# A change to a kernel

A Trainium2 kernel in raw Bass. Each change is traced through the code before it is run; then its result is given, and at the end why.

## The inputs

From the reference program:

~~~python
D_MODEL = 1024
BATCH = 1
SEQ = 256
DEPTH = 2
N_MIXERS = 2
ATTN_Q_HEADS = 16
ATTN_KV_HEADS = 2
ATTN_HEAD_DIM = 64
WINDOW = 128
ATTN_BLOCK = 128
RET_HEADS = 4
RET_QK_DIM = D_MODEL // RET_HEADS
RET_V_DIM = 2 * D_MODEL // RET_HEADS
RET_CHUNK = 128
ROPE_BASE = 10000.0
FFN_DIM = 2816
DEEPNORM_ALPHA = (2.0 * DEPTH) ** 0.25
DEEPNORM_BETA = (8.0 * DEPTH) ** -0.25
LN_EPS = 1e-5
GN_EPS = 1e-6
NEG_INF = -1e30
N_ATTN_LAYERS = (DEPTH + 1) // 2
N_RET_LAYERS = DEPTH // 2
ATTN_QKV_DIM = (ATTN_Q_HEADS + 2 * ATTN_KV_HEADS) * ATTN_HEAD_DIM
RET_PROJ_DIM = 2 * RET_HEADS * RET_QK_DIM + 2 * RET_HEADS * RET_V_DIM
kernel_name = "hybrid_swa_sink_retention_macaron_deepnorm"
_drawn_inputs = setup_inputs
def setup_inputs(seed: int = 0) -> dict:
    key = jax.random.key(seed)
    ks = jax.random.split(key, 14)
    f32 = jnp.float32
    D, F = D_MODEL, FFN_DIM
    nrm = lambda k, shape, s: jax.random.normal(k, shape, f32) * s
    return {
        "x": nrm(ks[0], (BATCH, SEQ, D), 1.0),
        "ln_g": 1.0 + nrm(ks[1], (DEPTH, 3, D), 0.02),
        "ln_b": nrm(ks[2], (DEPTH, 3, D), 0.02),
        "ffn1_w_gate_up": nrm(ks[3], (DEPTH, D, 2 * F), D ** -0.5),
        "ffn1_w_down": nrm(ks[4], (DEPTH, F, D), F ** -0.5 * DEEPNORM_BETA),
        "ffn2_w_gate_up": nrm(ks[5], (DEPTH, D, 2 * F), D ** -0.5),
        "ffn2_w_down": nrm(ks[6], (DEPTH, F, D), F ** -0.5 * DEEPNORM_BETA),
        "attn_w_qkv": nrm(ks[7], (N_ATTN_LAYERS, D, ATTN_QKV_DIM), D ** -0.5),
        "attn_b_qkv": nrm(ks[8], (N_ATTN_LAYERS, ATTN_QKV_DIM), 0.02),
        "attn_sinks": nrm(ks[9], (N_ATTN_LAYERS, ATTN_Q_HEADS), 1.0),
        "attn_w_o": nrm(ks[10], (N_ATTN_LAYERS, ATTN_Q_HEADS * ATTN_HEAD_DIM, D),
                        (ATTN_Q_HEADS * ATTN_HEAD_DIM) ** -0.5 * DEEPNORM_BETA),
        "attn_b_o": nrm(ks[11], (N_ATTN_LAYERS, D), 0.02),
        "ret_w_qkvg": nrm(ks[12], (N_RET_LAYERS, D, RET_PROJ_DIM), D ** -0.5),
        "ret_w_o": nrm(ks[13], (N_RET_LAYERS, RET_HEADS * RET_V_DIM, D),
                       (RET_HEADS * RET_V_DIM) ** -0.5 * DEEPNORM_BETA),
    }
def setup_inputs(seed=0):
    import zlib
    import numpy as np
    out = dict(_drawn_inputs(seed))
    spreads = {}
    factors = {'attn_b_qkv': 7.742, 'attn_sinks': 5.93, 'attn_b_o': 3.71}
    for name, (base, spread) in spreads.items():
        noise = np.random.default_rng([zlib.crc32(name.encode()), seed]).standard_normal(out[name].shape)
        drawn = base * np.exp(spread * noise) if base else spread * noise
        out[name] = __import__('jax').numpy.asarray(drawn.astype(out[name].dtype))
    for name, factor in factors.items():
        out[name] = (out[name] * factor).astype(out[name].dtype)
    return out
~~~

## The kernel

This version passes the check below. Parts that the changes do not touch are left out, as marked.

~~~python
import concourse.bass as bass
from concourse import mybir
from contextlib import ExitStack
P = 128
D = 1024
SEQ = 256
NT = SEQ // P
KD = D // P
FFN = 2816
HC = 256
NCH = FFN // HC
KF = FFN // P
NH, NKV, DH = 16, 2, 64
NB = NH // 2
RH, RQ, RV = 4, 256, 512
SLOT = 2048
RING = 4
BANK = 512
ALPHA = (2.0 * 2) ** 0.25
LN_EPS, GN_EPS = 1e-5, 1e-6
FFN_SLOTS = 2 * NCH + KF // 2
ATT_SLOTS = 1 + 4 + 4
RET_SLOTS = 24 + 8
FFN_BASE = [0, FFN_SLOTS + ATT_SLOTS, 2 * FFN_SLOTS + ATT_SLOTS, 3 * FFN_SLOTS + ATT_SLOTS + RET_SLOTS]
ATT_BASE = FFN_SLOTS
RET_BASE = 3 * FFN_SLOTS + ATT_SLOTS
N_SLOTS = 4 * FFN_SLOTS + ATT_SLOTS + RET_SLOTS
FFN_NORM = [0, 2, 3, 5]
ATT_NORM, RET_NORM = 1, 4
N_NORMS = 6
END_SLOT = [FFN_SLOTS, ATT_BASE + ATT_SLOTS, FFN_BASE[1] + FFN_SLOTS, FFN_BASE[2] + FFN_SLOTS,
            RET_BASE + RET_SLOTS, N_SLOTS]
def trunk(nc, x, weights, norm_rows, norm_cols, att_cols, sinks, att_rows, ident_in, mask_in, rope_in, decay_in, out):
    f32 = mybir.dt.float32
    f32r = mybir.dt.float32r
    ALU = mybir.AluOpType
    ACT = mybir.ActivationFunctionType
    AX = mybir.AxisListType
    ctx = ExitStack()
    with ctx:
        def sb(name, shape, dt=f32, within=ctx):
            return within.enter_context(nc.sbuf_tensor(name, shape, dt))
        def sem(name):
            return ctx.enter_context(nc.semaphore(name))
# ... lines 45 to 47 left out
        xT_hi = sb("xT_hi", [P, KD, SEQ], f32r)
        xT_lo = sb("xT_lo", [P, KD, SEQ], f32r)
        x_nat = sb("x_nat", [P, NT, D])
        z = sb("z", [P, NT, D])
        xT_full = sb("xT_full", [P, KD, P])
        gain_row = sb("gain_row", [P, D])
        bias_row = sb("bias_row", [P, D])
        cols = sb("cols", [P, 2, N_NORMS, KD])
        stats = sb("stats", [P, NT, 2, 6])
        moments = sb("moments", [P, NT, 2])
        rstd = sb("rstd", [P, NT, 1])
        shift = sb("shift", [P, 1])
        eps_pow = sb("eps_pow", [P, 3])
        ident = sb("ident", [P, P])
# ... lines 62 to 64 left out
        def ffn_tensors(f):
            with ExitStack() as r:
                return [sb(f"{n}{f}", s, d, r) for n, s, d in (
                    ("hT_hi", [P, KF, SEQ], f32r), ("hT_lo", [P, KF, SEQ], f32r),
                    ("silu_gate", [P, NT, HC], f32), ("h_nat", [P, NT, HC], f32))]
# ... lines 70 to 107 left out
        ps = [ctx.enter_context(nc.psum_tensor(f"bank{b}", [P, BANK], f32)) for b in range(8)]
        O = [[ps[7], ps[6]], [ps[1], ps[0]]]
        Y = [[ps[4 + 2 * t + n] for n in range(2)] for t in range(NT)]
# ... lines 111 to 114 left out
        x_loaded = [sem(f"x_loaded{t}") for t in range(NT)]
# ... lines 116 to 122 left out
        slots_used = sem("slots_used")
        y_ready = sem("y_ready")
        sums_ready = sem("sums_ready")
        stats_ready = sem("stats_ready")
        var_ready = sem("var_ready")
        rstd_ready = sem("rstd_ready")
        shift_ready = sem("shift_ready")
        xhat_ready = sem("xhat_ready")
        xT_psum = sem("xT_psum")
        xT_a_full = sem("xT_a_full")
        xT_a_hi = sem("xT_a_hi")
        xT_b_full = sem("xT_b_full")
        xT_b_hi = sem("xT_b_hi")
        xT_ready = sem("xT_ready")
        x_scaled = sem("x_scaled")
        xnat_ready = sem("xnat_ready")
        res_ready = sem("res_ready")
        eps_ready = sem("eps_ready")
        silu_ready = sem("silu_ready")
        h_ready = sem("h_ready")
# ... lines 143 to 185 left out
        def used(s):
            return s + 1
        block = ctx.enter_context(nc.Block())
        @block.sync
        def _(sp):
            def load(s, i=0):
                if s >= RING:
                    sp.wait_ge(lo_ready, s - RING + 1 + RING * i)
                sp.dma_start(w_raw[:, s % RING, :], weights[bass.ds((s + RING * i) * P, P), :]).then_inc(raw_loaded[s % RING], 16)
            for k in range(4):
                at = slice(k * BANK, (k + 1) * BANK)
                sp.dma_start(w_raw[:, 0, at], weights[0:P, at]).then_inc(first_raw[k] if k < 3 else raw_loaded[0], 16)
            for s in range(1, RING):
                load(s)
            sp.dma_start(cols[:], norm_cols).then_inc(cols_loaded, 16)
            with sp.Fori(0, N_SLOTS // RING - 1) as i:
                for s in range(RING, 2 * RING):
                    load(s, i)
            for s in range(N_SLOTS // RING * RING, N_SLOTS):
                load(s)
            for t in range(NT):
                for n in range(2):
                    sp.wait_ge(out_ready, 2 * t + n + 1)
                    sp.dma_start(out[t * P:(t + 1) * P, n * BANK:(n + 1) * BANK],
                                 z[:, t, n * BANK:(n + 1) * BANK]).then_inc(out_stored, 16)
            sp.wait_ge(out_stored, 16 * 2 * NT)
        @block.tensor
        def _(pe):
            def three(bank, hi, lo, whi, wlo, start, stop):
                nc.tensor.matmul(bank, hi, whi, start=start, stop=False)
                nc.tensor.matmul(bank, hi, wlo, start=False, stop=False)
                return nc.tensor.matmul(bank, lo, whi, start=False, stop=stop)
            def part(s, t, width, act_hi, act_lo, k, at, banks, start, stop, halves=None):
                tok = slice(t * P, (t + 1) * P)
                for n in halves or range(len(banks)):
                    w = slice(at * width + n * BANK, at * width + min(width, (n + 1) * BANK))
                    done = three(banks[n][:, 0:min(width, BANK)], act_hi[:, k, tok], act_lo[:, k, tok],
                                 w_hi[:, s % RING, w], w_lo[:, s % RING, w], start, stop)
                return done
            def wait_slot(s, i=0):
                pe.wait_ge(lo_ready, s + 1 + RING * i)
            def x_transposes(number, t, src):
                for half in range(2):
                    if number >= NT:
                        pe.wait_ge(xhat_ready, 2 * (number - NT) + half + 1)
                    for k in range(4):
                        f = slice((4 * half + k) * P, (4 * half + k + 1) * P)
                        done = nc.tensor.transpose(Y[t][half][:, k * P:(k + 1) * P], src[:, t, f], ident[:])
                    done.then_inc(xT_psum, 1)
            def norm_number(norm, t):
                return NT * (norm + 1) + t
            def opening(base, spec, norm):
                for t in range(NT):
                    number = norm_number(norm, t)
                    for j, (width, banks, parts) in enumerate(spec):
                        if t == 0 and j == 2:
                            if norm < 0:
                                pe.wait_ge(x_loaded[1], 16)
                            x_transposes(norm_number(norm, 1), 1, x_nat if norm < 0 else z)
                        if t == 0 and base + j > 0:
                            wait_slot(base + j)
                        for k0, first, last in parts:
                            for k in range(4):
                                if (j, k0 + k) in ((0, 0), (0, 2), (0, 4), (1, 4)):
                                    pe.wait_ge(xT_ready, 3 * number + 1 + (k0 + k) // 2)
                                if t == 0 and base + j == 0:
                                    pe.wait_ge(*((first_lo, k + 1) if k < 3 else (lo_ready, 1)))
                                done = part(base + j, t, width, xT_hi, xT_lo, k0 + k, k0 + k - parts[0][0], [banks[t]],
                                            first and k == 0, last and k == 3)
                        if t == 1:
                            done.then_inc(slots_used, 1)
            def closing(base, act_hi, act_lo, k0, norm, parted=None):
                for t in range(NT):
                    if parted:
                        pe.wait_ge(oT_ready, parted + t + 1)
                    for n in range(2):
                        for j in range(2):
# ... lines 263 to 269 left out
                            if t == 1 and n == 1:
                                done.then_inc(slots_used, 1)
                        if (t, n) != (1, 1):
                            done.then_inc(y_ready, 1)
            def output_slot(s, act_hi, act_lo, k0, first, between=None):
                wait_slot(s)
                for t in range(NT):
                    if t and between:
                        between()
                    for k in range(2):
                        done = part(s, t, D, act_hi, act_lo, k0 + k, k, Y[t], first and k == 0, False)
                done.then_inc(slots_used, 1)
# ... lines 282 to 290 left out
            def ffn(f):
                base = FFN_BASE[f]
                hT_hi, hT_lo, _, h_nat = ffn_bufs[f]
                pair = [[ps[0], ps[1]], [ps[2], ps[3]]]
                def h_transposes(c, bank, i=0):
                    pe.wait_ge(h_ready, 2 * (NCH * f + c) + 2 + 4 * i)
                    for b in range(2):
                        for t in range(NT):
                            done = nc.tensor.transpose(bank[:, (2 * b + t) * P:(2 * b + t + 1) * P],
                                                       h_nat[:, t, b * P:(b + 1) * P], ident[:])
                    done.then_inc(hT_psum, 1)
                opening(base, [(BANK, pair[0], [(0, True, False)]), (BANK, pair[0], [(4, False, True)]),
                               (BANK, pair[1], [(0, True, False)])], FFN_NORM[f] - 1)
                half_chunk(base + 3, 1, pair[1])
                h_transposes(0, ps[4])
                with pe.Fori(0, 4) as i:
                    for c in (2, 3):
                        pe.wait_ge(h_ready, 2 * (NCH * f + c - 2) + 2 + 4 * i)
                        half_chunk(base + 2 * c, 0, pair[c % 2], i)
                        h_transposes(c - 1, ps[4 + (c - 1) % 2], i)
                        half_chunk(base + 2 * c + 1, 1, pair[c % 2], i)
                pe.wait_ge(h_ready, 2 * (NCH * f + NCH - 3) + 2)
                half_chunk(base + 2 * NCH - 2, 0, pair[0])
                h_transposes(NCH - 2, ps[5])
                half_chunk(base + 2 * NCH - 1, 1, pair[0])
                down = base + 2 * NCH
                for d in range(NCH - 2):
                    pe.wait_ge(hT_ready, NCH * f + NCH - 1)
                    output_slot(down + d, hT_hi, hT_lo, 2 * d, d == 0)
                    if d == 0:
                        h_transposes(NCH - 1, ps[0])
                pe.wait_ge(hT_ready, NCH * f + NCH)
                closing(down + NCH - 2, hT_hi, hT_lo, 2 * (NCH - 2), FFN_NORM[f])
# ... lines 324 to 328 left out
                def k_transposes():
                    pe.wait_ge(kv_nat, NT)
                    for g in range(NKV):
                        for t in range(NT):
                            done = nc.tensor.transpose(ps[0][:, (2 * g + t) * P:(2 * g + t + 1) * P],
                                                       k_twice[:, t, g, :, :].rearrange("p a b -> p (a b)"), ident[:])
                    done.then_inc(kT_psum, 1)
                def q_transposes(n):
                    pe.wait_ge(q_nat_ready, n + 1)
                    for b in range(4):
                        for t in range(NT):
                            c = (2 * (b % 2) + t) * P
                            done = nc.tensor.transpose(ps[(2, 6)[n] + b // 2][:, c:c + P], q_nat[:, t, b * P:(b + 1) * P], ident[:])
                    done.then_inc(qT_psum, 1)
# ... lines 343 to 429 left out
                def ret_values(h):
                    pe.wait_ge(scT_ready, RH)
                    pe.wait_ge(rv_ready, 2 * h + 2)
                    if h:
                        pe.wait_ge(yn_ready, 2 * h)
                    nc.tensor.matmul(ps[6][:], scT[:, h, 0:P], rv[:, 0, :], start=True, stop=True)
                    nc.tensor.matmul(ps[7][:], scT[:, h, P:2 * P], rv[:, 0, :], start=True, stop=False)
                    nc.tensor.matmul(ps[7][:], scT[:, h, 2 * P:3 * P], rv[:, 1, :], start=False, stop=True).then_inc(ry_psum, 1)
# ... lines 438 to 488 left out
            pe.wait_ge(ident_loaded, 16)
            pe.wait_ge(x_loaded[0], 16)
            x_transposes(0, 0, x_nat)
            ffn(0)
# ... lines 493 to 498 left out
        def _(act):
            def split_hi(s, i=0):
                if s >= N_SLOTS:
                    return
                act.wait_ge(raw_loaded[s % RING], 16 * (s // RING + 1) + 16 * i)
                if s >= RING:
                    act.wait_ge(slots_used, used(s - RING) + RING * i)
                nc.scalar.activation(w_hi[:, s % RING, :], w_raw[:, s % RING, :], ACT.Copy).then_inc(hi_ready, 1)
            def first_slot_hi(k):
                act.wait_ge(first_raw[k] if k < 3 else raw_loaded[0], 16)
                at = slice(k * BANK, (k + 1) * BANK)
                nc.scalar.activation(w_hi[:, 0, at], w_raw[:, 0, at], ACT.Copy).then_inc(first_hi if k < 3 else hi_ready, 1)
            def first_x_hi(t):
                act.wait_ge(xT_psum, 2 * t + 2)
                nc.scalar.activation(xT_hi[:, 4:8, t * P:(t + 1) * P], Y[t][1][:].rearrange("p (k q) -> p k q", k=4),
                                     ACT.Copy).then_inc(xT_b_hi, 1)
            def norm_hi(norm, t):
                number = NT * (norm + 1) + t
                act.wait_ge(xT_psum, 2 * number + 2)
                act.wait_ge(xT_ready, 3 * number)
                act.wait_ge(cols_loaded, 16)
                for k in range(4, 8):
                    done = nc.scalar.activation(xT_full[:, k, :], Y[t][1][:, (k - 4) * P:(k - 3) * P], ACT.Identity,
                                                bias=cols[:, 1, norm, k:k + 1], scale=cols[:, 0, norm, k:k + 1])
                done.then_inc(xT_b_full, 1)
                act.wait_ge(xT_b_full, NT * norm + t + 1)
                nc.scalar.activation(xT_hi[:, 4:8, t * P:(t + 1) * P], xT_full[:, 4:8, :], ACT.Copy).then_inc(xT_b_hi, 1)
            def ffn(f):
                base = FFN_BASE[f]
                hT_hi, _, silu_gate, _ = ffn_bufs[f]
                def silu(c, i=0):
                    act.wait_ge(slots_used, used(base + 2 * c + 1) + RING * i)
                    if f or c:
                        act.wait_ge(h_ready, 2 * (NCH * f + c) + 4 * i)
                    for t in range(NT):
                        nc.scalar.activation(silu_gate[:, t, :], ps[2 * (c % 2) + t][:, 0:HC], ACT.Silu).then_inc(silu_ready, 1)
                def hidden_hi(c, bank, i=0):
                    act.wait_ge(hT_psum, NCH * f + c + 1 + 2 * i)
                    at = bass.ds(2 * c + 4 * i, 2) if not isinstance(i, int) else slice(2 * c, 2 * c + 2)
                    nc.scalar.activation(hT_hi[:, at, :], bank[:].rearrange("p (b q) -> p b q", b=2), ACT.Copy).then_inc(hT_hi_ready, 1)
                split_hi(base + 3)
                split_hi(base + 4)
                silu(0)
                split_hi(base + 5)
                split_hi(base + 6)
                hidden_hi(0, ps[4])
                with act.Fori(0, 4) as i:
                    for c in (2, 3):
                        silu(c - 1, i)
                        split_hi(base + 2 * c + 3, i)
                        hidden_hi(c - 1, ps[4 + (c - 1) % 2], i)
                        split_hi(base + 2 * c + 4, i)
                silu(NCH - 2)
                split_hi(base + 2 * NCH + 1)
                hidden_hi(NCH - 2, ps[5])
                split_hi(base + 2 * NCH + 2)
                silu(NCH - 1)
                split_hi(base + 2 * NCH + 3)
                hidden_hi(NCH - 1, ps[0])
                for s in range(2 * NCH + 4, FFN_SLOTS + 2):
                    split_hi(base + s)
                ending(FFN_NORM[f])
            def ending(norm):
                if norm == N_NORMS - 1:
                    return
                norm_hi(norm, 0)
                split_hi(END_SLOT[norm] + 2)
                act.wait_ge(shift_ready, norm + 1)
                for n in range(2):
                    half = slice(n * BANK, (n + 1) * BANK)
                    nc.scalar.activation(z[:, 1, half], z[:, 1, half], ACT.Identity, bias=shift[:],
                                         scale=rstd[:, 1, :]).then_inc(xhat_ready, 1)
                norm_hi(norm, 1)
            def attention():
                base = ATT_BASE
                def q_copy(n):
                    act.wait_ge(slots_used, used(base + (2, 4)[n]))
                    if n:
                        act.wait_ge(qT_psum, 1)
                    for t in range(NT):
                        done = nc.scalar.activation(q_nat[:, t, :], ps[(2, 6)[n] + t][:], ACT.Copy)
                    done.then_inc(q_nat_ready, 1)
                def exps(b):
                    act.wait_ge(peaks_ready, b + 1)
                    for i, (c, w) in enumerate(((0, 256), (256, 256), (512, P), (640, P))):
                        nc.scalar.activation(probs[:, b % 4, c:c + w], probs[:, b % 4, c:c + w], ACT.Exp, scale=-1.0,
                                             bias=neg_peak[:, b % 4, i:i + 1], accum_out=sums[:, b % 4, i:i + 1])
                    nc.scalar.activation(sink_exp[:, b % 4, :], sink_less[:, b % 4, :], ACT.Exp).then_inc(exps_ready, 1)
                def pT1_copy(b):
                    act.wait_ge(pT_psum, b + 1)
                    if b == 4:
                        act.wait_ge(o_psum, 2)
                    nc.scalar.activation(pT1[:, :, :, b % 4, :].rearrange("p k j q -> p j k q"),
                                         ps[2][:].rearrange("p (j k q) -> p j k q", j=2, k=2), ACT.Copy).then_inc(pT1_ready, 1)
                def o_hi(g):
                    for t in range(NT):
                        act.wait_ge(o_psum, 2 * g + t + 1)
                        nc.scalar.activation(oT_hi[:, 4 * g:4 * g + 4, t * P:(t + 1) * P],
                                             O[g][t][:].rearrange("p (b q) -> p b q", b=4), ACT.Copy).then_inc(oT_hi_ready, 1)
                split_hi(base + 3)
                split_hi(base + 4)
# ... lines 600 to 635 left out
            def retention():
                base = RET_BASE
                def rqk_copy(c):
                    act.wait_ge(rqkT_psum, c + 1)
                    for half in range(2):
                        done = nc.scalar.activation(rqkT[:, 4 * c + 2 * half:4 * c + 2 * half + 2, :],
                                                    ps[4 + half][:].rearrange("p (b q) -> p b q", b=2), ACT.Copy)
                    done.then_inc(rqkT_ready, 1)
                def v_copy(h):
                    act.wait_ge(slots_used, used(base + 9 + 4 * h))
                    if h:
                        act.wait_ge(ry_psum, h)
                    for t in range(NT):
                        nc.scalar.activation(rv[:, t, :], ps[t][:], ACT.Copy).then_inc(rv_ready, 1)
                def silu_of_g(h):
                    act.wait_ge(slots_used, used(base + 11 + 4 * h))
                    if h:
                        act.wait_ge(gated_ready, 2 * h)
                    for t in range(NT):
                        nc.scalar.activation(silu_g[:, t, :], ps[2 + t][:], ACT.Silu).then_inc(silu_g_ready, 1)
                def gated_hi(h, banks):
                    act.wait_ge(gT_psum, h + 1)
                    for half in range(2):
                        nc.scalar.activation(gT_hi[:, 4 * h + 2 * half:4 * h + 2 * half + 2, :],
                                             banks[half][:].rearrange("p (b q) -> p b q", b=2), ACT.Copy).then_inc(gT_hi_ready, 1)
                for s in (3, 4, 5, 6):
                    split_hi(base + s)
# ... lines 663 to 680 left out
                gated_hi(RH - 1, [ps[0], ps[1]])
                for s in range(28, RET_SLOTS + 2):
                    split_hi(base + s)
                ending(RET_NORM)
            act.dma_start(x_nat[:, 0, :], x[0:P, :]).then_inc(x_loaded[0], 16)
            act.dma_start(ident[:], ident_in).then_inc(ident_loaded, 16)
            act.dma_start(x_nat[:, 1, :], x[P:2 * P, :]).then_inc(x_loaded[1], 16)
            first_slot_hi(0)
            first_x_hi(0)
            for k in range(1, 4):
                first_slot_hi(k)
            split_hi(1)
            split_hi(2)
# ... lines 694 to 701 left out
        def _(dve):
            def split_lo(s, i=0):
                if s >= N_SLOTS:
                    return
                dve.wait_ge(hi_ready, s + 1 + RING * i)
                nc.vector.tensor_tensor(w_lo[:, s % RING, :], w_raw[:, s % RING, :], w_hi[:, s % RING, :],
                                        ALU.subtract).then_inc(lo_ready, 1)
            def first_slot_lo(k):
                dve.wait_ge(first_hi if k < 3 else hi_ready, min(k, 2) + 1 if k < 3 else 1)
                at = slice(k * BANK, (k + 1) * BANK)
                nc.vector.tensor_tensor(w_lo[:, 0, at], w_raw[:, 0, at], w_hi[:, 0, at],
                                        ALU.subtract).then_inc(first_lo if k < 3 else lo_ready, 1)
            def low_parts(number, t, source):
                tok = slice(t * P, (t + 1) * P)
                dve.wait_ge(xT_b_hi, number + 1)
                nc.vector.tensor_tensor(xT_lo[:, 4:8, tok], source, xT_hi[:, 4:8, tok], ALU.subtract).then_inc(xT_ready, 1)
            def both_parts(number, t, k, source):
                at = (slice(None), slice(k, k + 2), slice(t * P, (t + 1) * P))
                nc.vector.tensor_copy(xT_hi[at], source).then_inc(xT_a_hi, 1)
                dve.wait_ge(xT_a_hi, 2 * number + k // 2 + 1)
                nc.vector.tensor_tensor(xT_lo[at], source, xT_hi[at], ALU.subtract).then_inc(xT_ready, 1)
            def first_x(t):
                dve.wait_ge(xT_psum, 2 * t + 1)
                a, b = (Y[t][half][:].rearrange("p (k q) -> p k q", k=4) for half in range(2))
                for k in (0, 2):
                    both_parts(t, t, k, a[:, k:k + 2, :])
                low_parts(t, t, b)
            def norm_sum(norm, t, n):
                index = NT * norm + t
                if (t, n) == (1, 1):
                    dve.wait_ge(slots_used, END_SLOT[norm])
                else:
                    dve.wait_ge(y_ready, 3 * norm + 2 * t + n + 1)
                if n == 0 and norm == 0:
                    dve.wait_ge(x_loaded[t], 16)
                elif n == 0:
                    dve.wait_ge(xnat_ready, index - 1)
                if n == 0 and norm == ATT_NORM:
                    dve.wait_ge(res_ready, t + 1)
                half = slice(n * BANK, (n + 1) * BANK)
                nc.vector.scalar_tensor_tensor(z[:, t, half], x_nat[:, t, half], 1.0 if norm == ATT_NORM else ALPHA,
                                               Y[t][n][:], ALU.mult, ALU.add).then_inc(sums_ready, 1)
            def norm_stats(norm, t, n):
                dve.wait_ge(sums_ready, 4 * (NT * norm + t) + 2 * n + 1)
                nc.vector.bn_stats(stats[:, t, n, :], z[:, t, n * BANK:(n + 1) * BANK]).then_inc(sums_ready, 1)
            def norm_moments(norm, t):
                dve.wait_ge(sums_ready, 4 * (NT * norm + t) + 4)
                nc.vector.bn_aggr(moments[:, t, :], stats[:, t, :, :].rearrange("p a b -> p (a b)")).then_inc(stats_ready, 1)
            def norm_apply(norm, t):
                dve.wait_ge(rstd_ready, NT * norm + t + 1)
                for n in range(2):
                    half = slice(n * BANK, (n + 1) * BANK)
                    nc.vector.tensor_scalar(z[:, t, half], z[:, t, half], moments[:, t, 0:1], rstd[:, t, :],
                                            ALU.subtract, ALU.mult).then_inc(xhat_ready, 1)
            def norm_parts(norm, t):
                number = NT * (norm + 1) + t
                dve.wait_ge(xT_psum, 2 * number + 1)
                dve.wait_ge(cols_loaded, 16)
                dve.wait_ge(xT_ready, 3 * number)
                for k in (0, 2):
                    for i in (k, k + 1):
                        done = nc.vector.tensor_scalar(xT_full[:, i, :], Y[t][0][:, i * P:(i + 1) * P],
                                                       cols[:, 0, norm, i:i + 1], cols[:, 1, norm, i:i + 1], ALU.mult, ALU.add)
                    done.then_inc(xT_a_full, 1)
                    dve.wait_ge(xT_a_full, 2 * (NT * norm + t) + k // 2 + 1)
                    both_parts(number, t, k, xT_full[:, k:k + 2, :])
                low_parts(number, t, xT_full[:, 4:8, :])
            def ending(norm):
                if norm == N_NORMS - 1:
                    return
                for n in range(2):
                    norm_sum(norm, 0, n)
                    norm_stats(norm, 0, n)
                norm_moments(norm, 0)
                norm_apply(norm, 0)
                norm_sum(norm, 1, 0)
                norm_parts(norm, 0)
                norm_stats(norm, 1, 0)
                norm_sum(norm, 1, 1)
                norm_stats(norm, 1, 1)
                norm_moments(norm, 1)
                split_lo(END_SLOT[norm] + 2)
                norm_parts(norm, 1)
            def last_norm():
                norm = N_NORMS - 1
                for t in range(NT):
# ... lines 788 to 790 left out
                    norm_moments(norm, t)
                    dve.wait_ge(rows_loaded, 32 * N_NORMS)
                    dve.wait_ge(stats_ready, NT * norm + t + 1)
                    for n in range(2):
                        half = slice(n * BANK, (n + 1) * BANK)
# ... lines 796 to 803 left out
            def ffn(f):
                base = FFN_BASE[f]
                hT_hi, hT_lo, silu_gate, h_nat = ffn_bufs[f]
                def gate(c, i=0):
                    if f or c:
                        dve.wait_ge(hT_psum, NCH * f + c + 2 * i)
                    for t in range(NT):
                        dve.wait_ge(silu_ready, 2 * (NCH * f + c) + t + 1 + 4 * i)
                        nc.vector.scalar_tensor_tensor(h_nat[:, t, :], ps[2 * (c % 2) + t][:, HC:2 * HC], 0.5,
                                                       silu_gate[:, t, :], ALU.mult, ALU.mult).then_inc(h_ready, 1)
                def hidden_lo(c, bank, i=0):
                    dve.wait_ge(hT_hi_ready, NCH * f + c + 1 + 2 * i)
                    at = bass.ds(2 * c + 4 * i, 2) if not isinstance(i, int) else slice(2 * c, 2 * c + 2)
                    nc.vector.tensor_tensor(hT_lo[:, at, :], bank[:].rearrange("p (b q) -> p b q", b=2), hT_hi[:, at, :],
                                            ALU.subtract).then_inc(hT_ready, 1)
                split_lo(base + 3)
                split_lo(base + 4)
                gate(0)
                split_lo(base + 5)
                split_lo(base + 6)
                hidden_lo(0, ps[4])
                with dve.Fori(0, 4) as i:
                    for c in (2, 3):
                        gate(c - 1, i)
                        split_lo(base + 2 * c + 3, i)
                        hidden_lo(c - 1, ps[4 + (c - 1) % 2], i)
                        split_lo(base + 2 * c + 4, i)
                gate(NCH - 2)
                split_lo(base + 2 * NCH + 1)
                hidden_lo(NCH - 2, ps[5])
                split_lo(base + 2 * NCH + 2)
                gate(NCH - 1)
                split_lo(base + 2 * NCH + 3)
                hidden_lo(NCH - 1, ps[0])
                for s in range(2 * NCH + 4, FFN_SLOTS + 2):
                    split_lo(base + s)
                ending(FFN_NORM[f])
# ... lines 841 to 843 left out
                def link(instruction):
                    step[0] += 1
                    instruction.then_inc(soft_step, 1)
                    dve.wait_ge(soft_step, step[0])
                def q_scaled(n):
                    dve.wait_ge(qT_psum, n + 1)
                    for b in range(4):
                        done = nc.vector.tensor_scalar(qT[:, 4 * n + b, :], ps[(2, 6)[n] + b // 2][:, (b % 2) * SEQ:(b % 2 + 1) * SEQ],
                                                       bq_col[:, 4 * n + b:4 * n + b + 1], -DH ** -0.5, ALU.add, ALU.mult)
                    done.then_inc(qT_ready, 1)
# ... lines 854 to 872 left out
                def totals(b):
                    dve.wait_ge(exps_ready, b + 1)
                    link(nc.vector.tensor_tensor(total[:, b % 4, :], sums[:, b % 4, :], sink_exp[:, b % 4, :], ALU.add))
                    nc.vector.reciprocal(inv[:, b % 4, :], total[:, b % 4, :]).then_inc(inv_ready, 1)
                def pT0_copy(b):
                    dve.wait_ge(pT_psum, b + 1)
                    if b == 4:
                        dve.wait_ge(o_psum, 1)
                    nc.vector.tensor_copy(pT0[:, :, b % 4, :], ps[3][:, 0:256].rearrange("p (j q) -> p j q", j=2)).then_inc(pT0_ready, 1)
                def o_lo(g):
                    for t in range(NT):
                        dve.wait_ge(oT_hi_ready, 2 * g + t + 1)
                        at = (slice(None), slice(4 * g, 4 * g + 4), slice(t * P, (t + 1) * P))
                        nc.vector.tensor_tensor(oT_lo[at], O[g][t][:].rearrange("p (b q) -> p b q", b=4),
                                                oT_hi[at], ALU.subtract).then_inc(oT_ready, 1)
# ... lines 888 to 956 left out
                def decayed(h):
                    dve.wait_ge(scT_psum, h + 1)
                    nc.vector.tensor_tensor(scT[:, h, :], ps[6 + h % 2][:, 0:384], decay[:, h, :], ALU.mult).then_inc(scT_ready, 1)
                def group_stats(h):
                    dve.wait_ge(ry_psum, h + 1)
                    for t in range(NT):
                        nc.vector.bn_stats(gn_stats[:, t, :], ps[6 + t][:]).then_inc(gn_step, 1)
                    for t in range(NT):
                        dve.wait_ge(gn_step, 2 * h + t + 1)
                        nc.vector.bn_aggr(gn_moments[:, t, :], gn_stats[:, t, :]).then_inc(gn_stats_ready, 1)
                def group_norm(h):
                    dve.wait_ge(gn_rstd_ready, 2 * h + 2)
                    if h:
                        dve.wait_ge(gT_psum, h)
                    for t in range(NT):
                        nc.vector.tensor_scalar(y_nat[:, t, :], ps[6 + t][:], gn_moments[:, t, 0:1], gn_rstd[:, t, :],
                                                ALU.subtract, ALU.mult).then_inc(yn_ready, 1)
                def gated(h):
                    for t in range(NT):
                        dve.wait_ge(silu_g_ready, 2 * h + t + 1)
                        dve.wait_ge(yn_ready, 2 * h + t + 1)
                        nc.vector.tensor_tensor(y_nat[:, t, :], y_nat[:, t, :], silu_g[:, t, :], ALU.mult).then_inc(gated_ready, 1)
                def gated_lo(h, banks):
                    for half in range(2):
                        dve.wait_ge(gT_hi_ready, 2 * h + half + 1)
                        at = slice(4 * h + 2 * half, 4 * h + 2 * half + 2)
                        done = nc.vector.tensor_tensor(gT_lo[:, at, :], banks[half][:].rearrange("p (b q) -> p b q", b=2),
                                                       gT_hi[:, at, :], ALU.subtract)
                    done.then_inc(gT_ready, 1)
# ... lines 986 to 1010 left out
                    gated(h)
                    split_lo(base + 15 + 4 * h)
                gated_lo(RH - 1, [ps[0], ps[1]])
                for s in range(28, RET_SLOTS + 2):
                    split_lo(base + s)
                ending(RET_NORM)
            first_x(0)
            for k in range(4):
                first_slot_lo(k)
            split_lo(1)
            split_lo(2)
            first_x(1)
            ffn(0)
            attention()
# ... lines 1025 to 1028 left out
            last_norm()
        @block.gpsimd
        def _(pool):
            def rows_for(norm):
                for j, row in enumerate((gain_row, bias_row)):
                    pool.dma_start(row[:], norm_rows[j, norm:norm + 1, :].broadcast_to([P, D])).then_inc(rows_loaded, 16)
            def reciprocal_roots(norm):
                for t in range(NT):
                    index = NT * norm + t
                    pool.wait_ge(stats_ready, index + 1)
                    nc.gpsimd.tensor_tensor(rstd[:, t, :], moments[:, t, 1:2], eps_pow[:, 0:1], ALU.add).then_inc(var_ready, 1)
                    pool.wait_ge(var_ready, index + 1)
                    nc.gpsimd.tensor_tensor(rstd[:, t, :], rstd[:, t, :], eps_pow[:, 2:3], ALU.pow).then_inc(rstd_ready, 1)
                pool.wait_ge(rstd_ready, NT * (norm + 1))
                nc.gpsimd.tensor_scalar(shift[:], moments[:, 1, 0:1], rstd[:, 1, :], -1.0, ALU.mult, ALU.mult).then_inc(shift_ready, 1)
            def residual(norm):
                pool.wait_ge(rows_loaded, 32 * (norm + 1))
                for t in range(NT):
                    index = NT * norm + t
                    pool.wait_ge(xhat_ready, 2 * index + 2)
                    nc.gpsimd.tensor_tensor(x_nat[:, t, :], z[:, t, :], gain_row[:], ALU.mult).then_inc(x_scaled, 1)
                    pool.wait_ge(x_scaled, index + 1)
                    nc.gpsimd.tensor_tensor(x_nat[:, t, :], x_nat[:, t, :], bias_row[:], ALU.add).then_inc(xnat_ready, 1)
            def norm_of(norm, loads=None):
                reciprocal_roots(norm)
                if loads:
                    pool.wait_ge(slots_used, END_SLOT[norm])
                    loads()
                if norm < N_NORMS - 1:
                    residual(norm)
                    pool.wait_ge(xnat_ready, NT * (norm + 1))
                    rows_for(norm + 1)
            def attention_constants():
                pool.dma_start(mask[:], mask_in).then_inc(att_consts, 16)
                pool.dma_start(bq_col[:], att_cols).then_inc(att_consts, 16)
                pool.dma_start(sink[:], sinks).then_inc(att_consts, 16)
                pool.dma_start(bv_row[:], att_rows[0:1, D:D + NKV * DH].broadcast_to([P, NKV * DH])).then_inc(att_consts, 16)
                pool.dma_start(bo_row[:], att_rows[0:1, 0:D].broadcast_to([P, D])).then_inc(att_consts, 16)
            def retention_constants():
                pool.dma_start(rope[:], rope_in).then_inc(ret_consts, 16)
                pool.dma_start(decay[:], decay_in).then_inc(ret_consts, 16)
            nc.gpsimd.memset(eps_pow[:, 0:1], LN_EPS)
            nc.gpsimd.memset(eps_pow[:, 1:2], GN_EPS)
            nc.gpsimd.memset(eps_pow[:, 2:3], -0.5).then_inc(eps_ready, 1)
            pool.wait_ge(eps_ready, 1)
            rows_for(0)
            norm_of(0, attention_constants)
            for b in range(NB):
                pool.wait_ge(inv_ready, b + 1)
                for at, i, w in ((0, 0, 2 * P), (4 * P, 2, P)):
                    p = probs[:, b % 4, at:at + 2 * w].rearrange("p (j k) -> p j k", j=2)
                    done = nc.gpsimd.tensor_tensor(p, p, inv[:, b % 4, i:i + 2, None].broadcast_to([P, 2, w]), ALU.mult)
# ... lines 1081 to 1084 left out
            for h in range(RH):
                for t in range(NT):
                    index = NT * h + t
                    pool.wait_ge(gn_stats_ready, index + 1)
                    nc.gpsimd.tensor_tensor(gn_rstd[:, t, :], gn_moments[:, t, 1:2], eps_pow[:, 1:2], ALU.add).then_inc(gn_var, 1)
                    pool.wait_ge(gn_var, index + 1)
                    nc.gpsimd.tensor_tensor(gn_rstd[:, t, :], gn_rstd[:, t, :], eps_pow[:, 2:3], ALU.pow).then_inc(gn_rstd_ready, 1)
            norm_of(4)
            norm_of(5)
def pack_slots(w, columns):
    import numpy as np
    k = w.shape[0] // P
    blocks = w.reshape(k, P, -1)[:, :, columns]
    per_slot = SLOT // len(columns)
    assert k % per_slot == 0
    return np.transpose(blocks.reshape(k // per_slot, per_slot, P, len(columns)), (0, 2, 1, 3)).reshape(-1, P, SLOT)
def kernel(x, ln_g, ln_b, ffn1_w_gate_up, ffn1_w_down, ffn2_w_gate_up, ffn2_w_down,
# ... lines 1102 to 1106 left out
    def add_ffn(w_gate_up, w_down):
        for c in range(NCH):
            at = np.arange(c * HC, (c + 1) * HC)
            slots.append(pack_slots(w_gate_up, np.concatenate([at, FFN + at])))
        slots.append(pack_slots(w_down, np.arange(D)))
# ... lines 1112 to 1131 left out
    pairs = attn_sinks[0].reshape(NB, 2)
# ... lines 1133 to 1136 left out
    ident = np.eye(P, dtype=f)
# ... lines 1138 to 1151 left out
    handles = {n: nc.dram_tensor(n, a.shape, f32, kind="ExternalInput").ap() for n, a in arrays.items()}
    out = nc.dram_tensor("out", (SEQ, D), f32, kind="ExternalOutput").ap()
# ... lines 1154 to 1157 left out
~~~

## The check

Each version is built for the chip and then run in the instruction-level simulator with its race detector on. The run must end, and the outputs must be finite and agree with the reference within bounds. A version can fail by a data race, a semaphore race, a deadlock, NaN or inf, wrong values, a read of memory that it has not written, or a refusal by the build. The simulator fills memory that was never written with NaN and refuses most reads of bytes that still belong to an earlier tile.

## Change 1, to the kernel above

~~~diff
--- before.py
+++ after.py
@@ -133,7 +133,8 @@
         xT_a_hi = sem("xT_a_hi")
         xT_b_full = sem("xT_b_full")
         xT_b_hi = sem("xT_b_hi")
-        xT_ready = sem("xT_ready")
+        xT_a_ready = sem("xT_a_ready")
+        xT_b_ready = sem("xT_b_ready")
         x_scaled = sem("x_scaled")
         xnat_ready = sem("xnat_ready")
         res_ready = sem("res_ready")
@@ -195,8 +196,10 @@
             for k in range(4):
                 at = slice(k * BANK, (k + 1) * BANK)
                 sp.dma_start(w_raw[:, 0, at], weights[0:P, at]).then_inc(first_raw[k] if k < 3 else raw_loaded[0], 16)
-            for s in range(1, RING):
-                load(s)
+            load(1)
+            sp.dma_start(x_nat[:, 1, :], x[P:2 * P, :]).then_inc(x_loaded[1], 16)
+            load(2)
+            load(3)
             sp.dma_start(cols[:], norm_cols).then_inc(cols_loaded, 16)
             with sp.Fori(0, N_SLOTS // RING - 1) as i:
                 for s in range(RING, 2 * RING):
@@ -225,12 +228,12 @@
             def wait_slot(s, i=0):
                 pe.wait_ge(lo_ready, s + 1 + RING * i)
             def x_transposes(number, t, src):
+                if number >= NT:
+                    pe.wait_ge(xhat_ready, 2 * (number - NT) + 2)
                 for half in range(2):
-                    if number >= NT:
-                        pe.wait_ge(xhat_ready, 2 * (number - NT) + half + 1)
-                    for k in range(4):
-                        f = slice((4 * half + k) * P, (4 * half + k + 1) * P)
-                        done = nc.tensor.transpose(Y[t][half][:, k * P:(k + 1) * P], src[:, t, f], ident[:])
+                    for i, k in enumerate((0, 1, 4, 5)):
+                        f = slice((2 * half + k) * P, (2 * half + k + 1) * P)
+                        done = nc.tensor.transpose(Y[t][half][:, i * P:(i + 1) * P], src[:, t, f], ident[:])
                     done.then_inc(xT_psum, 1)
             def norm_number(norm, t):
                 return NT * (norm + 1) + t
@@ -246,8 +249,8 @@
                             wait_slot(base + j)
                         for k0, first, last in parts:
                             for k in range(4):
-                                if (j, k0 + k) in ((0, 0), (0, 2), (0, 4), (1, 4)):
-                                    pe.wait_ge(xT_ready, 3 * number + 1 + (k0 + k) // 2)
+                                if k % 2 == 0 and (j, k0) in ((0, 0), (0, 4), (1, 4)):
+                                    pe.wait_ge(xT_b_ready if k else xT_a_ready, 2 * number + 1 + k0 // 4)
                                 if t == 0 and base + j == 0:
                                     pe.wait_ge(*((first_lo, k + 1) if k < 3 else (lo_ready, 1)))
                                 done = part(base + j, t, width, xT_hi, xT_lo, k0 + k, k0 + k - parts[0][0], [banks[t]],
@@ -510,19 +513,21 @@
                 nc.scalar.activation(w_hi[:, 0, at], w_raw[:, 0, at], ACT.Copy).then_inc(first_hi if k < 3 else hi_ready, 1)
             def first_x_hi(t):
                 act.wait_ge(xT_psum, 2 * t + 2)
-                nc.scalar.activation(xT_hi[:, 4:8, t * P:(t + 1) * P], Y[t][1][:].rearrange("p (k q) -> p k q", k=4),
-                                     ACT.Copy).then_inc(xT_b_hi, 1)
+                pairs = xT_hi[:, :, t * P:(t + 1) * P].rearrange("p (h e k) q -> p h e k q", h=2, e=2)[:, :, 1, :, :]
+                nc.scalar.activation(pairs, Y[t][1][:].rearrange("p (h k q) -> p h k q", h=2, k=2), ACT.Copy).then_inc(xT_b_hi, 2)
             def norm_hi(norm, t):
                 number = NT * (norm + 1) + t
                 act.wait_ge(xT_psum, 2 * number + 2)
-                act.wait_ge(xT_ready, 3 * number)
+                act.wait_ge(xT_b_ready, 2 * number)
                 act.wait_ge(cols_loaded, 16)
-                for k in range(4, 8):
-                    done = nc.scalar.activation(xT_full[:, k, :], Y[t][1][:, (k - 4) * P:(k - 3) * P], ACT.Identity,
-                                                bias=cols[:, 1, norm, k:k + 1], scale=cols[:, 0, norm, k:k + 1])
-                done.then_inc(xT_b_full, 1)
-                act.wait_ge(xT_b_full, NT * norm + t + 1)
-                nc.scalar.activation(xT_hi[:, 4:8, t * P:(t + 1) * P], xT_full[:, 4:8, :], ACT.Copy).then_inc(xT_b_hi, 1)
+                for k in (2, 6):
+                    for i in range(2):
+                        at = ((k - 2) // 2 + i) * P
+                        done = nc.scalar.activation(xT_full[:, k + i, :], Y[t][1][:, at:at + P], ACT.Identity,
+                                                    bias=cols[:, 1, norm, k + i:k + i + 1], scale=cols[:, 0, norm, k + i:k + i + 1])
+                    done.then_inc(xT_b_full, 1)
+                    act.wait_ge(xT_b_full, 2 * (NT * norm + t) + k // 4 + 1)
+                    nc.scalar.activation(xT_hi[:, k:k + 2, t * P:(t + 1) * P], xT_full[:, k:k + 2, :], ACT.Copy).then_inc(xT_b_hi, 1)
             def ffn(f):
                 base = FFN_BASE[f]
                 hT_hi, _, silu_gate, _ = ffn_bufs[f]
@@ -564,10 +569,7 @@
                 norm_hi(norm, 0)
                 split_hi(END_SLOT[norm] + 2)
                 act.wait_ge(shift_ready, norm + 1)
-                for n in range(2):
-                    half = slice(n * BANK, (n + 1) * BANK)
-                    nc.scalar.activation(z[:, 1, half], z[:, 1, half], ACT.Identity, bias=shift[:],
-                                         scale=rstd[:, 1, :]).then_inc(xhat_ready, 1)
+                nc.scalar.activation(z[:, 1, :], z[:, 1, :], ACT.Identity, bias=shift[:], scale=rstd[:, 1, :]).then_inc(xhat_ready, 2)
                 norm_hi(norm, 1)
             def attention():
                 base = ATT_BASE
@@ -684,7 +686,6 @@
                 ending(RET_NORM)
             act.dma_start(x_nat[:, 0, :], x[0:P, :]).then_inc(x_loaded[0], 16)
             act.dma_start(ident[:], ident_in).then_inc(ident_loaded, 16)
-            act.dma_start(x_nat[:, 1, :], x[P:2 * P, :]).then_inc(x_loaded[1], 16)
             first_slot_hi(0)
             first_x_hi(0)
             for k in range(1, 4):
@@ -711,21 +712,19 @@
                 at = slice(k * BANK, (k + 1) * BANK)
                 nc.vector.tensor_tensor(w_lo[:, 0, at], w_raw[:, 0, at], w_hi[:, 0, at],
                                         ALU.subtract).then_inc(first_lo if k < 3 else lo_ready, 1)
-            def low_parts(number, t, source):
-                tok = slice(t * P, (t + 1) * P)
-                dve.wait_ge(xT_b_hi, number + 1)
-                nc.vector.tensor_tensor(xT_lo[:, 4:8, tok], source, xT_hi[:, 4:8, tok], ALU.subtract).then_inc(xT_ready, 1)
             def both_parts(number, t, k, source):
                 at = (slice(None), slice(k, k + 2), slice(t * P, (t + 1) * P))
                 nc.vector.tensor_copy(xT_hi[at], source).then_inc(xT_a_hi, 1)
-                dve.wait_ge(xT_a_hi, 2 * number + k // 2 + 1)
-                nc.vector.tensor_tensor(xT_lo[at], source, xT_hi[at], ALU.subtract).then_inc(xT_ready, 1)
+                dve.wait_ge(xT_a_hi, 2 * number + k // 4 + 1)
+                nc.vector.tensor_tensor(xT_lo[at], source, xT_hi[at], ALU.subtract).then_inc(xT_a_ready, 1)
             def first_x(t):
                 dve.wait_ge(xT_psum, 2 * t + 1)
                 a, b = (Y[t][half][:].rearrange("p (k q) -> p k q", k=4) for half in range(2))
-                for k in (0, 2):
-                    both_parts(t, t, k, a[:, k:k + 2, :])
-                low_parts(t, t, b)
+                for k in (0, 4):
+                    both_parts(t, t, k, a[:, k // 2:k // 2 + 2, :])
+                    at = (slice(None), slice(k + 2, k + 4), slice(t * P, (t + 1) * P))
+                    dve.wait_ge(xT_b_hi, 2 * t + 2)
+                    nc.vector.tensor_tensor(xT_lo[at], b[:, k // 2:k // 2 + 2, :], xT_hi[at], ALU.subtract).then_inc(xT_b_ready, 1)
             def norm_sum(norm, t, n):
                 index = NT * norm + t
                 if (t, n) == (1, 1):
@@ -757,15 +756,15 @@
                 number = NT * (norm + 1) + t
                 dve.wait_ge(xT_psum, 2 * number + 1)
                 dve.wait_ge(cols_loaded, 16)
-                dve.wait_ge(xT_ready, 3 * number)
-                for k in (0, 2):
+                dve.wait_ge(xT_a_ready, 2 * number)
+                for k in (0, 4):
                     for i in (k, k + 1):
-                        done = nc.vector.tensor_scalar(xT_full[:, i, :], Y[t][0][:, i * P:(i + 1) * P],
+                        at = (i - k // 2) * P
+                        done = nc.vector.tensor_scalar(xT_full[:, i, :], Y[t][0][:, at:at + P],
                                                        cols[:, 0, norm, i:i + 1], cols[:, 1, norm, i:i + 1], ALU.mult, ALU.add)
                     done.then_inc(xT_a_full, 1)
-                    dve.wait_ge(xT_a_full, 2 * (NT * norm + t) + k // 2 + 1)
+                    dve.wait_ge(xT_a_full, 2 * (NT * norm + t) + k // 4 + 1)
                     both_parts(number, t, k, xT_full[:, k:k + 2, :])
-                low_parts(number, t, xT_full[:, 4:8, :])
             def ending(norm):
                 if norm == N_NORMS - 1:
                     return
@@ -1014,8 +1013,9 @@
                 for s in range(28, RET_SLOTS + 2):
                     split_lo(base + s)
                 ending(RET_NORM)
+            first_slot_lo(0)
             first_x(0)
-            for k in range(4):
+            for k in range(1, 4):
                 first_slot_lo(k)
             split_lo(1)
             split_lo(2)
@@ -1032,15 +1032,18 @@
             def rows_for(norm):
                 for j, row in enumerate((gain_row, bias_row)):
                     pool.dma_start(row[:], norm_rows[j, norm:norm + 1, :].broadcast_to([P, D])).then_inc(rows_loaded, 16)
-            def reciprocal_roots(norm):
-                for t in range(NT):
-                    index = NT * norm + t
-                    pool.wait_ge(stats_ready, index + 1)
-                    nc.gpsimd.tensor_tensor(rstd[:, t, :], moments[:, t, 1:2], eps_pow[:, 0:1], ALU.add).then_inc(var_ready, 1)
-                    pool.wait_ge(var_ready, index + 1)
-                    nc.gpsimd.tensor_tensor(rstd[:, t, :], rstd[:, t, :], eps_pow[:, 2:3], ALU.pow).then_inc(rstd_ready, 1)
-                pool.wait_ge(rstd_ready, NT * (norm + 1))
-                nc.gpsimd.tensor_scalar(shift[:], moments[:, 1, 0:1], rstd[:, 1, :], -1.0, ALU.mult, ALU.mult).then_inc(shift_ready, 1)
+            def reciprocal_root(norm, t):
+                index = NT * norm + t
+                pool.wait_ge(stats_ready, index + 1)
+                nc.gpsimd.tensor_tensor(rstd[:, t, :], moments[:, t, 1:2], eps_pow[:, 0:1], ALU.add).then_inc(var_ready, 1)
+                pool.wait_ge(var_ready, index + 1)
+                nc.gpsimd.tensor_tensor(rstd[:, t, :], rstd[:, t, :], eps_pow[:, 2:3], ALU.pow).then_inc(rstd_ready, 1)
+            def low_parts(norm, t):
+                number = NT * (norm + 1) + t
+                for k in (2, 6):
+                    at = (slice(None), slice(k, k + 2), slice(t * P, (t + 1) * P))
+                    pool.wait_ge(xT_b_hi, 2 * number + k // 4 + 1)
+                    nc.gpsimd.tensor_tensor(xT_lo[at], xT_full[:, k:k + 2, :], xT_hi[at], ALU.subtract).then_inc(xT_b_ready, 1)
             def residual(norm):
                 pool.wait_ge(rows_loaded, 32 * (norm + 1))
                 for t in range(NT):
@@ -1050,7 +1053,14 @@
                     pool.wait_ge(x_scaled, index + 1)
                     nc.gpsimd.tensor_tensor(x_nat[:, t, :], x_nat[:, t, :], bias_row[:], ALU.add).then_inc(xnat_ready, 1)
             def norm_of(norm, loads=None):
-                reciprocal_roots(norm)
+                reciprocal_root(norm, 0)
+                if norm < N_NORMS - 1:
+                    low_parts(norm, 0)
+                reciprocal_root(norm, 1)
+                if norm < N_NORMS - 1:
+                    pool.wait_ge(rstd_ready, NT * (norm + 1))
+                    nc.gpsimd.tensor_scalar(shift[:], moments[:, 1, 0:1], rstd[:, 1, :], -1.0, ALU.mult, ALU.mult).then_inc(shift_ready, 1)
+                    low_parts(norm, 1)
                 if loads:
                     pool.wait_ge(slots_used, END_SLOT[norm])
                     loads()
@@ -1071,6 +1081,7 @@
             nc.gpsimd.memset(eps_pow[:, 1:2], GN_EPS)
             nc.gpsimd.memset(eps_pow[:, 2:3], -0.5).then_inc(eps_ready, 1)
             pool.wait_ge(eps_ready, 1)
+            pool.wait_ge(slots_used, 1)
             rows_for(0)
             norm_of(0, attention_constants)
             for b in range(NB):
~~~

### Trace

1. The hunks, in order.
- Semaphores: `xT_ready` becomes `xT_a_ready` and `xT_b_ready`.
- SP: `x_nat[:, 1, :]` is loaded between slots 1 and 2; `x_loaded[1]`.
- `x_transposes`: one wait for both halves; bank `Y[t][0]` takes chunks 0, 1, 4, 5 and `Y[t][1]` takes 2, 3, 6, 7.
- `opening`: the waits alternate over the two new semaphores.
- ACT `first_x_hi`, `norm_hi`: chunks 2, 3, 6, 7 of `xT_hi` and `xT_full`; `xT_b_hi`, `xT_b_full`.
- ACT `ending`: one activation over `z[:, 1, :]`, `xhat_ready` plus 2.
- ACT start: the `x_nat` load leaves this queue.
- DVE: `low_parts` removed; `both_parts`, `first_x`, `norm_parts` renumbered; `first_slot_lo(0)` moves before `first_x(0)`.
- Pool: `reciprocal_root` per t, new `low_parts` writing `xT_lo`, `shift` skipped for norm 5, a new wait on `slots_used`.

2. Chunk placement. Half 0 has `f` from `2 * 0 + k`, so chunks 0, 1, 4, 5 at bank positions 0 to 3. Half 1 gives 2, 3, 6, 7. In `norm_parts`, `at = (i - k // 2) * P` gives 0, 1 for i = 0, 1 and 2, 3 for i = 4, 5. In `norm_hi`, `(k - 2) // 2 + i` gives 0, 1 for k = 2 and 2, 3 for k = 6, with `cols` index `k + i`. In `first_x`, k = 4 reads `a[:, 2:4]` into chunks 4, 5 and `b[:, 2:4]` into 6, 7. In `first_x_hi`, `(h e k)` with h = 2, e = 2 leaves k = 2; e = 1 selects 2, 3, 6, 7, matching `(h k q)` of the bank. That operand has partition plus three free steps, with partitions from dim 0. Every chunk lands where it is named.

3. Counts. `xT_a_hi`, `xT_a_ready` and `xT_b_ready` rise by 2 per number; `xT_b_hi` rises by 2 at once in `first_x_hi` and 1 + 1 in `norm_hi`. Number 0: DVE waits `xT_b_hi` 2. Number 1: 4. Number 2 (norm 0, t = 0): Pool waits 5 then 6. Number 11 (norm 4, t = 1): 23 then 24. `xT_b_full` for norm 0, t = 1 is 3 then 4; `xT_a_full` the same. Producers and waits agree.

4. Does the PE wait before each first use? For an FFN, j = 0, k0 = 0: k = 0 waits `xT_a_ready` 2n + 1 (chunks 0, 1) and k = 2 waits `xT_b_ready` 2n + 1 (chunks 2, 3). j = 1, k0 = 4 waits 2n + 2 on each (4, 5 and 6, 7). Slot 2 rereads chunks 0 to 3. A slot 0 with both part groups is covered by (0, 4). Number 0 has the DVE order a, b, a, b, so each value means the intended pair. The specs of attention and retention are in left-out lines; the same keys as before select the waits.

5. `xT_b_ready` has two incrementing engines, DVE in `first_x` and Pool in `low_parts`. Could a Pool increment stand in for a DVE one? Pool's first needs `xT_b_hi` 5, which ACT gives only after `act.wait_ge(xT_b_ready, 2 * number)` with number 2, that is 4, all of DVE's increments. The two sets are ordered.

6. `xT_full` is shared by both t. ACT writes chunks 2, 3, 6, 7 for number n after `xT_b_ready` 2n, so Pool has read the previous ones. DVE writes 0, 1, 4, 5 after `xT_a_ready` 2n, its own reads done. No engine now reads the other's half except Pool. Pool's read of `xT_full[:, k:k + 2, :]` has no wait on `xT_b_full`, but ACT itself waits on it before the copy that raises `xT_b_hi`, so Pool's wait carries it.

7. `xT_hi` and `xT_lo` overwrite against old matmuls: ACT and DVE start after `xT_psum`, from a transpose behind those matmuls on the PE; the Trainium skill's TensorE page states that matmuls complete in program order. Pool's write of `xT_lo` follows ACT's `xT_b_hi`, hence the same point. The `xT_hi` bytes Pool reads are rewritten only after `xT_b_ready` 2n. These orders hold.

8. PSUM banks. In the norm path `Y[t][1]` is read only by ACT and `Y[t][0]` only by DVE. In `first_x`, DVE reads `b` after `xT_b_hi` 2t + 2, with ACT's read over. In an FFN the next PE writer, `h_transposes(0, ps[4])`, follows `opening`, whose waits for both t reach back to both readers. During the t = 0 transposes DVE may read `Y[1][0]`, another bank. No pair meets.

9. `xhat_ready`: t = 0 gives 1 + 1 on DVE, t = 1 gives 2 on ACT. The wait `2 * (number - NT) + 2` is 2 for number 2 and 4 for number 3; `residual` waits 2 and 4. Can ACT's 2 arrive before DVE's? ACT has first passed `norm_hi(norm, 0)`, whose `xT_psum` follows the transposes that waited for 2. Ordered. Is an increment of 2 legal on a compute instruction? The Trainium skill's overview states compute semaphores by 1 as a key constraint, while `then_inc` takes a count; the printed lines do not settle it, so a refusal stays a small risk.

10. Deadlock through Pool's new order. `reciprocal_root(norm, 0)` gives `rstd_ready`; DVE `norm_apply` gives `xhat_ready`; PE transposes; ACT `norm_hi(norm, 0)` gives `xT_b_hi`; Pool's `low_parts(norm, 0)` proceeds. DVE `norm_moments(norm, 1)` needs `slots_used` END_SLOT and its own `norm_parts`, neither of which waits on Pool's second root. Then root 1, `shift`, ACT's z, PE's t = 1 transposes, `norm_hi(norm, 1)`, `low_parts(norm, 1)`. The PE's slots base + 0 and base + 1 are split before `ending`, and slot base + 2 is waited for after the t = 1 transposes. No cycle. `closing`'s own lines are partly left out.

11. `residual` and `loads` now run after `low_parts(norm, 1)`. `loads` keeps its `slots_used` wait, so it moves only later. `norm_sum` of the next norm still waits `xnat_ready`, index − 1; nothing before that on ACT or PE feeds back to Pool's position.

12. `shift` for norm 5 is not written. ACT returns from `ending` at `N_NORMS - 1`, so its wait `shift_ready` norm + 1 tops out at 5, and norms 0 to 4 write five times. `last_norm` is partly left out; its printed lines use moments. Before `shift`, Pool waits `rstd_ready` NT * (norm + 1), covering its own write.

13. Startup. DVE's `first_slot_lo(0)` waits `first_hi` 1, ACT's first instruction after its loads; then `first_x(0)`, whose `xT_b_hi` 2 comes next on ACT. PE's k = 1 waits `first_lo` 2, from DVE after `first_x(0)`, which needs nothing more from PE. `x_nat[:, 1, :]` keeps one 16 increment, with PE and `norm_sum` waiting on it. Pool's `slots_used` 1 comes from PE slot 0 at t = 1; before it, PE needs ACT, DVE and DMAs only, and no rows. The t = 1 tiles come from `first_x(1)` after `split_lo(2)`, whose raw slot has no Pool dependence.

14. Operands. Pool's `low_parts` uses SBUF only, as the skill requires of GpSimd, with the shapes and dtypes of the removed DVE subtract. Each core reads its own partitions, and nothing Pool itself wrote.

15. The forecast: no race, cycle or misplaced chunk was found. The riskiest new access is Pool's `xT_lo` write and `xT_full` read in `low_parts`; `pool.wait_ge(xT_b_hi, 2 * number + k // 4 + 1)` with ACT's `act.wait_ge(xT_b_ready, 2 * number)` closes it. The residue is the increment by 2 and the left-out lines. The version should pass.

Verdict before the run: it passes the check (chance of passing: 86 in 100).

### Result

The version passed the check.

## Why change 1 passed

A near version failed with a data race:

~~~text
PsumBankConflict: PSUM bank conflict (core 0): DVE READ(bank5) and the earlier Activation READ(bank5) both use PSUM bank 5, partitions 0-31, and nothing orders them: the earlier instruction is Activation instruction #6 and engine DVE is only synchronized with Activation instructions through #5.
Prior Instruction I-3971 : ACT Activation out=[dt.float32r@xT_hi_set+1536:[[2048, 128], [256, 2], [1, 128]]] in=[dt.float32@bank5_set+256:[[512, 128], [1, 256]], 0, 1, 0] func=ActivationFunctionType.Copy  update:S[xT_b_hi]++1
[cut]
~~~

From that version to this one (the hunks that bear on the fault; 12 others are left out):

~~~diff
--- before.py
+++ after.py
@@ -509,15 +512,12 @@
                 at = slice(k * BANK, (k + 1) * BANK)
                 nc.scalar.activation(w_hi[:, 0, at], w_raw[:, 0, at], ACT.Copy).then_inc(first_hi if k < 3 else hi_ready, 1)
-            def pair_hi(t, k, source):
-                nc.scalar.activation(xT_hi[:, k:k + 2, t * P:(t + 1) * P], source, ACT.Copy).then_inc(xT_b_hi, 1)
             def first_x_hi(t):
                 act.wait_ge(xT_psum, 2 * t + 2)
-                for k in (2, 6):
-                    at = (k - 2) // 2 * P
-                    pair_hi(t, k, Y[t][1][:, at:at + 2 * P].rearrange("p (k q) -> p k q", k=2))
+                pairs = xT_hi[:, :, t * P:(t + 1) * P].rearrange("p (h e k) q -> p h e k q", h=2, e=2)[:, :, 1, :, :]
+                nc.scalar.activation(pairs, Y[t][1][:].rearrange("p (h k q) -> p h k q", h=2, k=2), ACT.Copy).then_inc(xT_b_hi, 2)
             def norm_hi(norm, t):
                 number = NT * (norm + 1) + t
                 act.wait_ge(xT_psum, 2 * number + 2)
-                act.wait_ge(xT_ready, 4 * number)
+                act.wait_ge(xT_b_ready, 2 * number)
                 act.wait_ge(cols_loaded, 16)
                 for k in (2, 6):
@@ -717,13 +713,9 @@
                 nc.vector.tensor_tensor(w_lo[:, 0, at], w_raw[:, 0, at], w_hi[:, 0, at],
                                         ALU.subtract).then_inc(first_lo if k < 3 else lo_ready, 1)
-            def low_parts(number, t, k, source):
-                at = (slice(None), slice(k, k + 2), slice(t * P, (t + 1) * P))
-                dve.wait_ge(xT_b_hi, 2 * number + k // 4 + 1)
-                nc.vector.tensor_tensor(xT_lo[at], source, xT_hi[at], ALU.subtract).then_inc(xT_ready, 1)
             def both_parts(number, t, k, source):
                 at = (slice(None), slice(k, k + 2), slice(t * P, (t + 1) * P))
                 nc.vector.tensor_copy(xT_hi[at], source).then_inc(xT_a_hi, 1)
                 dve.wait_ge(xT_a_hi, 2 * number + k // 4 + 1)
-                nc.vector.tensor_tensor(xT_lo[at], source, xT_hi[at], ALU.subtract).then_inc(xT_ready, 1)
+                nc.vector.tensor_tensor(xT_lo[at], source, xT_hi[at], ALU.subtract).then_inc(xT_a_ready, 1)
             def first_x(t):
                 dve.wait_ge(xT_psum, 2 * t + 1)
@@ -731,5 +723,7 @@
                 for k in (0, 4):
                     both_parts(t, t, k, a[:, k // 2:k // 2 + 2, :])
-                    low_parts(t, t, k + 2, b[:, k // 2:k // 2 + 2, :])
+                    at = (slice(None), slice(k + 2, k + 4), slice(t * P, (t + 1) * P))
+                    dve.wait_ge(xT_b_hi, 2 * t + 2)
+                    nc.vector.tensor_tensor(xT_lo[at], b[:, k // 2:k // 2 + 2, :], xT_hi[at], ALU.subtract).then_inc(xT_b_ready, 1)
             def norm_sum(norm, t, n):
                 index = NT * norm + t
~~~

The delicate place is PSUM bank 5, `Y[0][1]`, at startup: ACT copies it into `xT_hi` and DVE subtracts from the same bank. The PSUM page of the Trainium skill counts two engines reading one bank and quadrant at once as a collision, even at disjoint columns; the message applies the same rule.

The near version's `first_x_hi` made two reads of the bank, each raising `xT_b_hi` by 1. For number 0 its `low_parts` waited `2 * number + k // 4 + 1`, that is 1 at k = 2, so DVE could read bank 5 while ACT's second copy still ran. The message fits: I-3971 reads `bank5_set+256` and writes `xT_hi_set+1536`, chunk 6 at 256 columns each, and DVE is synchronized "only through #5". The DVE instruction is not named; the subtract for k = 2 is likely.

Here one activation reads the whole bank and adds 2, and DVE waits `dve.wait_ge(xT_b_hi, 2 * t + 2)` before both subtracts. ACT's read has then ended. In the norm path the subtract reads `xT_full` in SBUF, so Pool needs no PSUM there, and the waits by pair, `2 * number + k // 4 + 1`, are safe. Neither version was run on a chip.

The trace in hindsight. Step 8 decided it: "DVE reads `b` after `xT_b_hi` 2t + 2, with ACT's read over" is the order the near version lacked. The last step ranked Pool's `low_parts` as riskier.

Step 8 is false in "`Y[t][1]` is read only by ACT": `norm_sum` on DVE also reads `Y[t][n]` with n = 1, ordered earlier through the sums and the transposes. Step 14 is false in "with the shapes and dtypes of the removed DVE subtract": that one took four chunks, `xT_hi[:, 4:8, tok]`; Pool's takes two. Step 4 is false in "the same keys as before select the waits": the old test matched `(j, k0 + k)` against four pairs, the new one matches `(j, k0)` against three at even `k`, which adds a wait at `k` = 2 of the groups (0, 4) and (1, 4).

Step 9's doubt, the increment by 2, is settled for the build and simulator, not for a chip. Steps 4, 10 and 12 met left-out lines.

To carry over. When one engine's copy out of a PSUM bank is split or merged, check that another engine reading that bank and quadrant after it waits for the last read of it, not only for the columns it needs.
